# A change to a kernel

A Trainium2 kernel in Tile. Each change is traced through the code before it is run; then its result is given, and at the end why.

## The inputs

From the reference program:

~~~python
D_MODEL = 1024
BATCH = 1
SEQ = 256
DEPTH = 1
N_MIXERS = 4
NORM_EPS = 1e-6
NEG_INF = -1e30
F32 = jnp.float32
MOBA_HEADS = 16
MOBA_HEAD_DIM = D_MODEL // MOBA_HEADS
MOBA_BLOCK = 256
MOBA_TOPK = 3
MOBA_Q_CHUNK = 16
RWKV_HEAD_DIM = 64
RWKV_HEADS = D_MODEL // RWKV_HEAD_DIM
RWKV_DECAY_LORA = 64
RWKV_AAA_LORA = 64
RWKV_GATE_LORA = 160
RWKV_GN_EPS = 64e-5
RWKV_N_MIX = 6
SSD_D_INNER = 2 * D_MODEL
SSD_HEAD_DIM = 64
SSD_HEADS = SSD_D_INNER // SSD_HEAD_DIM
SSD_GROUPS = 4
SSD_STATE = 128
SSD_CONV = 4
SSD_CHUNK = 128
SSD_CONV_DIM = SSD_D_INNER + 2 * SSD_GROUPS * SSD_STATE
SSD_IN_DIM = SSD_D_INNER + SSD_CONV_DIM + SSD_HEADS
SSD_NORM_EPS = 1e-5
CONF_KERNEL = 31
CONF_LN_EPS = 1e-5
D_FF = 2816
FFN_CONV = 3
HEAD_DIM = 64
N_SB_HEADS = 8
N_FOX_HEADS = 8
SB_WIDTH = N_SB_HEADS * HEAD_DIM
FOX_WIDTH = N_FOX_HEADS * HEAD_DIM
MIX_WIDTH = SB_WIDTH + FOX_WIDTH
IN_WIDTH = 3 * SB_WIDTH + 3 * FOX_WIDTH + N_FOX_HEADS
BLOCK_Q = 128
N_MOD = 9
EPS = 1e-6
def setup_inputs(seed=0):
    out = dict(first_inputs(seed))
    for name, value in second_inputs(seed + 1).items():
        if name != "x":
            out[name + "_2"] = value
    return out
def setup_inputs(seed=0):
    import zlib
    import numpy as np
    out = dict(_drawn_inputs(seed))
    spreads = {}
    factors = {'norm_mix': 6.647,
     'norm_ffn': 3.605,
     'ffn_conv_b': 6.878,
     'b_mod_2': 3.667,
     'g_ffn1_2': 6.365,
     'g_mix_2': 4.587,
     'g_q_2': 8.0,
     'g_k_2': 8.0,
     'g_ffn2_2': 7.975}
    for name, (base, spread) in spreads.items():
        noise = np.random.default_rng([zlib.crc32(name.encode()), seed]).standard_normal(out[name].shape)
        drawn = base * np.exp(spread * noise) if base else spread * noise
        out[name] = jnp.asarray(drawn.astype(out[name].dtype))
    for name, factor in factors.items():
        out[name] = (out[name] * factor).astype(out[name].dtype)
    return out
~~~

## The kernel

This version passes the check below.

~~~python
from contextlib import ExitStack
import numpy as np
import concourse.bass as bass
import concourse.tile as tile
from concourse import mybir
from concourse.masks import make_identity
from concourse._compat import with_exitstack
F32 = mybir.dt.float32
F32R = mybir.dt.float32r
AF = mybir.ActivationFunctionType
ALU = mybir.AluOpType
AX = mybir.AxisListType
P = 128
T = 256
D = 1024
KT = D // P
NJ = 2816 // P
NPAIR = 8
PC = 1024
EPS = 1e-6
BIG = float(2.0**100)
def _stream():
    s = []
    for w in ("a", "b"):
        for p in range(NPAIR):
            s += [(w, "q", p), (w, "k", p)]
            if p == 2:
                s += [(w, "v", i) for i in range(4)]
            if p == V1_AFTER[w]:
                s += [(w, "v", i) for i in range(4, 8)]
        s += [(w, "o", p) for p in range(NPAIR)]
        for f in ("0", "1") if w == "a" else ("2",):
            for j in range(NJ):
                s += [(f, "g", j), (f, "u", j)]
                if j >= LAG:
                    s.append((f, "d", j - LAG))
            s += [(f, "d", j) for j in range(NJ - LAG, NJ)]
    return s
LAG = 3
V1_AFTER = {"a": 7, "b": 7}
PIECES = _stream()
NPIECES = len(PIECES)
PER_LOAD = 2
LOAD_AHEAD = 6
SPLIT_AHEAD = 4
SPLIT_DELAY = 200
FIRST = 4
HALVES = set(PIECES)
SB_FOX = [0, 1, 2, 3, 4, 5, 6, 7]
VEC = {}
_off = 0
for _n, _w in (("nm", 8), ("nf", 8), ("nfin", 8), ("g1", 8), ("gm", 8), ("g2", 8), ("bmod", 72),
               ("gq", 4), ("gk", 4), ("cw0", 44), ("cw1", 44), ("cw2", 44), ("cb", 44), ("bf", 1)):
    VEC[_n] = (_off, _w)
    _off += _w
NVEC = _off
@with_exitstack
def block_kernel(ctx: ExitStack, tc: tile.TileContext, xT, vec, crep, wstream, wf, wmod, out):
    nc = tc.nc
    act, dve, pool, pe = nc.scalar, nc.vector, nc.gpsimd, nc.tensor
    const = ctx.enter_context(tc.tile_pool(name="const", bufs=1))
    work = ctx.enter_context(tc.tile_pool(name="work", bufs=2))
    wpool = ctx.enter_context(tc.tile_pool(name="wpool", bufs=3))
    psum = ctx.enter_context(tc.tile_pool(name="psum", bufs=2, space=bass.MemoryType.PSUM))
    uid = [0]
    def nm(s):
        uid[0] += 1
        return f"{s}_{uid[0]}"
    def ctile(shape, name, dt=F32):
        return const.tile(shape, dt, tag=name, name=name)
    def small(tag, shape, bufs=2):
        return work.tile(shape, F32, tag=tag, name=nm(tag), bufs=bufs)
    def dense_bank():
        return psum.tile([P, 512], F32, tag="dense", name=nm("dense"), bufs=2)
    def side_bank():
        return psum.tile([P, 512], F32, tag="side", name=nm("side"), bufs=2)
    def acc_bank(i):
        return psum.tile([P, 512], F32, tag=f"acc{i}", name=nm("acc"), bufs=1)
    def wt(n=512):
        return work.tile([P, 512], F32, tag="w", name=nm("w"), bufs=7)[:, 0:n]
    def pt(n=384):
        return work.tile([P, 384], F32R, tag="pt", name=nm("pt"), bufs=8)[:, 0:n]
    def f32(ap):
        return ap.bitcast(F32)
    def mm(o, lhsT, rhs, start=False, stop=False):
        tc.keep_in_program_order(pe.matmul(o, lhsT, rhs, start=start, stop=stop, skip_group_check=True))
    def mm3(o, sh, sl, mh, ml, start=False, stop=False):
        mm(o, sh, mh, start=start)
        mm(o, sh, ml)
        mm(o, sl, mh, stop=stop)
    def transpose(o, i):
        n = i.shape[0]
        tc.keep_in_program_order(pe.transpose(o, i, ident[0:n, 0:n]))
    side = []
    def later(n, fn):
        side.append([n, fn])
    def step(n):
        for t in side:
            t[0] -= n
        while True:
            due = [t for t in side if t[0] <= 0]
            if not due:
                return
            side.remove(due[0])
            due[0][1]()
    def hurry():
        step(max(1, min(t[0] for t in side)))
    vecs = ctile([P, NVEC], "vecs")
    x = ctile([P, KT, T], "x")
    nc.sync.dma_start(vecs[:, 0:8], vec[:, 0:8])
    nc.sync.dma_start(x[:, 0:2], xT[:, 0:2])
    def vcol(name, i=0, n=1):
        o = VEC[name][0] + i
        return vecs[:, o : o + n]
    index_of = {pc: i for i, pc in enumerate(PIECES)}
    raw, hi, lo = {}, {}, {}
    state = {"loaded": 0, "split": 0}
    def first_load(t, n):
        for h in (0, PC // 2):
            for o in (h, h + PC):
                nc.sync.dma_start(t[:, o : o + PC // 2], wstream[:, n * PC + o : n * PC + o + PC // 2])
            if n == 0 and h == 0:
                nc.sync.dma_start(x[:, 2:4], xT[:, 2:4])
                nc.sync.dma_start(x[:, 4:8], xT[:, 4:8])
    def load_to(i):
        while state["loaded"] <= min(i, NPIECES - 1):
            n = state["loaded"]
            k = min(PER_LOAD, NPIECES - n)
            t = wpool.tile([P, PER_LOAD * PC], F32, tag="w32", name=nm("w32"), bufs=4)
            if n < FIRST:
                first_load(t, n)
            else:
                nc.sync.dma_start(t[:, : k * PC], wstream[:, n * PC : (n + k) * PC])
            for i_ in range(k):
                raw[PIECES[n + i_]] = t[:, i_ * PC : (i_ + 1) * PC]
            state["loaded"] += k
    def split_to(i):
        while state["split"] <= min(i, NPIECES - 1):
            pc = PIECES[state["split"]]
            load_to(state["split"])
            pr = tc.cur_priority
            n = 2 if state["split"] < FIRST or pc in HALVES else 1
            tc.cur_priority = pr + SPLIT_DELAY * (state["split"] >= FIRST)
            h = wpool.tile([P, PC], F32R, tag="wh", name=nm("wh"), bufs=6)
            l = wpool.tile([P, PC], F32R, tag="wl", name=nm("wl"), bufs=6)
            for c in (slice(i_ * PC // n, (i_ + 1) * PC // n) for i_ in range(n)):
                act.copy(h[:, c], raw[pc][:, c])
                dve.tensor_tensor(out=l[:, c], in0=raw[pc][:, c], in1=f32(h[:, c]), op=ALU.subtract)
            tc.cur_priority = pr
            hi[pc], lo[pc] = h, l
            state["split"] += 1
    def weights(pc):
        i = index_of[pc]
        load_to(i + LOAD_AHEAD)
        split_to(i + SPLIT_AHEAD)
        return hi[pc], lo[pc]
    load_to(3)
    nc.sync.dma_start(vecs[:, 8:NVEC], vec[:, 8:NVEC])
    wfs = ctile([P, KT, 8], "wfs")
    act.dma_start(wfs, wf)
    def big(tag, dt):
        return const.tile([P, 1536], dt, tag=tag, name=nm(tag), bufs=1)
    vh, vl = [None, None], [None, None]
    def v_alloc():
        for i in range(2):
            for lst, tag in ((vh, "va" if i == 0 else "vb"), (vl, "vc" if i == 0 else "vd")):
                lst[i] = big(tag, F32R).rearrange("p (t a f) -> p t a f", t=2, a=4)
                pool.memset(f32(lst[i][:, :, :, 64:128]), 0.0)
    ident = ctile([P, P], "ident")
    make_identity(nc, ident)
    identr = ctile([P, P], "identr", F32R)
    dve.tensor_copy(identr, ident)
    ones = ctile([P, P], "ones")
    pool.memset(ones, 1.0)
    mhalf = ctile([P, 8], "mhalf")
    pool.memset(mhalf, -0.5)
    cmask = ctile([P, T], "cmask")
    pool.memset(cmask, 0.0)
    pool.affine_select(out=cmask[:, P:T], in_=cmask[:, P:T], compare_op=ALU.is_ge,
                       fill=BIG, base=0, pattern=[[-1, P]], channel_multiplier=1)
    tmp = wt(P)
    pool.memset(tmp, 0.0)
    pool.affine_select(out=tmp, in_=tmp, compare_op=ALU.is_gt,
                       fill=-BIG, base=0, pattern=[[1, P]], channel_multiplier=-1)
    smask = ctile([P, P], "smask", F32R)
    dve.tensor_copy(smask, tmp)
    tmp2 = wt(T)
    pool.memset(tmp2, -1.0)
    pool.affine_select(out=tmp2[:, 0:P], in_=tmp2[:, 0:P], compare_op=ALU.is_ge,
                       fill=0.0, base=0, pattern=[[-1, P]], channel_multiplier=1)
    ntri = ctile([P, T], "ntri", F32R)
    dve.tensor_copy(ntri, tmp2)
    ctri = ctile([P, P], "ctri")
    pool.memset(ctri, 1.0)
    pool.affine_select(out=ctri, in_=ctri, compare_op=ALU.is_ge,
                       fill=0.0, base=0, pattern=[[1, P]], channel_multiplier=-1)
    hsel = ctile([P, 2], "hsel")
    pool.memset(hsel, 1.0)
    pool.affine_select(out=hsel[:, 0:1], in_=hsel[:, 0:1], compare_op=ALU.is_ge,
                       fill=0.0, base=63, pattern=[[0, 1]], channel_multiplier=-1)
    pool.affine_select(out=hsel[:, 1:2], in_=hsel[:, 1:2], compare_op=ALU.is_ge,
                       fill=0.0, base=-64, pattern=[[0, 1]], channel_multiplier=1)
    tmp3 = wt(8)
    pool.memset(tmp3, 0.0)
    for b in (0, -32):
        pool.affine_select(out=tmp3, in_=tmp3, compare_op=ALU.not_equal, fill=1.0, base=b,
                           pattern=[[-1, 8]], channel_multiplier=1)
    fsel = ctile([P, 8], "fsel", F32R)
    dve.tensor_copy(fsel, tmp3)
    ftr = ctile([P, T], "ftr", F32R)
    pool.memset(f32(ftr), 0.0)
    lf40 = ctile([P, 2, 40], "lf40")
    pool.memset(lf40, 0.0)
    gf2 = ctile([P, KT, 2], "gf2")
    pool.memset(gf2[:, :, 0], 1.0)
    pool.tensor_tensor(out=gf2[:, :, 1], in0=vcol("nfin", 0, 8), in1=vcol("nfin", 0, 8), op=ALU.mult)
    hh = ctile([P, KT, T + 2], "hh", F32R)
    hl = ctile([P, KT, T + 2], "hl", F32R)
    osto = ctile([P, 2, NPAIR, T], "osto", F32R)
    modacc = ctile([P, 72], "modacc")
    mod = ctile([P, 72], "mod")
    cst = {}
    mstate = {"loaded": 0, "done": 0}
    def mod_start(limit):
        mstate["limit"] = limit
        cst["c"] = big("vd", F32)[:, 0:D]
        act.dma_start(cst["c"], crep)
        act.activation(cst["c"], cst["c"], AF.Silu)
    def mod_load(to):
        while mstate["loaded"] < min(to, mstate["limit"]):
            i = mstate["loaded"]
            raw[("m", i)] = big(("va", "vb", "vc")[i % 3], F32)[:, 0:D]
            nc.sync.dma_start(raw[("m", i)], wmod[:, i])
            mstate["loaded"] += 1
    def mod_steps(j, j0, j1, total):
        if not j0 <= j <= j1:
            return
        n = j1 - j0 + 1
        for _ in range((j - j0 + 1) * total // n - (j - j0) * total // n):
            i = mstate["done"]
            mod_load(i + 3)
            tc.keep_in_program_order(
                dve.scalar_tensor_tensor(out=raw[("m", i)], in0=raw[("m", i)], scalar=1.0, in1=cst["c"],
                                         op0=ALU.mult, op1=ALU.mult, accum_out=modacc[:, i : i + 1]))
            mstate["done"] += 1
    def mod_vectors(s, gname):
        o = 24 * s
        dve.tensor_tensor(out=mod[:, o : o + 16], in0=modacc[:, o : o + 16],
                          in1=vcol("bmod", o, 16), op=ALU.add)
        a = ctile([P, 8], f"ga{s}")
        dve.scalar_tensor_tensor(out=a, in0=mod[:, o + 8 : o + 16], scalar=1.0, in1=vcol(gname, 0, 8),
                                 op0=ALU.add, op1=ALU.mult)
        return a, mod[:, o : o + 8]
    def mod_gate(s, f):
        o = 24 * s + 16
        dve.tensor_tensor(out=mod[:, o : o + 8], in0=modacc[:, o : o + 8],
                          in1=vcol("bmod", o, 8), op=ALU.add)
        g = ctile([P, 8], f"gate{s}")
        dve.tensor_scalar(g, mod[:, o : o + 8], 1.0, f, op0=ALU.add, op1=ALU.mult)
        return g
    def rstd(s):
        u = small("nu", [P, 2])
        dve.tensor_scalar(u, s, 1.0 / D, EPS, op0=ALU.mult, op1=ALU.add)
        r = small("nr", [P, 2])
        pool.tensor_tensor(out=r, in0=u, in1=mhalf[:, 0:2], op=ALU.pow)
        return r
    def spread_start(rs):
        dg = wt(T).rearrange("p (i q) -> p i q", i=2)
        for i in range(2):
            dve.tensor_scalar(dg[:, i], ones, rs[:, i : i + 1], None, op0=ALU.mult)
        return dg
    def spread_end(dg):
        r = side_bank()
        for i in range(2):
            transpose(r[:, i * P : (i + 1) * P], dg[:, i])
        row = small("row", [P, T])
        act.copy(row, r[:, 0:T])
        return row
    def raw_tile(k, g):
        act.activation(hh[:, k, 0:T], x[:, k], AF.Copy, scale=g[:, k : k + 1])
        dve.scalar_tensor_tensor(out=hl[:, k, 0:T], in0=x[:, k], scalar=g[:, k : k + 1],
                                 in1=f32(hh[:, k, 0:T]), op0=ALU.mult, op1=ALU.subtract)
    def apply_norm(row, g, shift):
        for k in range(KT):
            t = wt(T)
            dve.scalar_tensor_tensor(out=t, in0=x[:, k], scalar=g[:, k : k + 1], in1=row,
                                     op0=ALU.mult, op1=ALU.mult)
            if shift is None:
                act.copy(hh[:, k, 0:T], t)
                dve.tensor_tensor(out=hl[:, k, 0:T], in0=t, in1=f32(hh[:, k, 0:T]), op=ALU.subtract)
            else:
                act.activation(hh[:, k, 0:T], t, AF.Identity, bias=shift[:, k : k + 1])
                dve.scalar_tensor_tensor(out=hl[:, k, 0:T], in0=t, scalar=shift[:, k : k + 1],
                                         in1=f32(hh[:, k, 0:T]), op0=ALU.add, op1=ALU.subtract)
    def begin(g, shift, units, final_g=None, wait=22, then=None):
        n = T if shift is None else T + 2
        if shift is not None:
            for i in range(2):
                act.copy(hh[:, :, T + i], shift)
                dve.tensor_tensor(out=hl[:, :, T + i], in0=shift, in1=f32(hh[:, :, T + i]), op=ALU.subtract)
        sb = side_bank()
        rows_, sq = [], []
        if final_g is None:
            total = wt(T)
            act.activation(total, x[:, 0], AF.Square)
            for k in range(1, KT):
                q = wt(T)
                act.activation(q, x[:, k], AF.Square)
                pool.tensor_tensor(out=total, in0=total, in1=q, op=ALU.add)
        def tiny(k):
            q = wt(T)
            act.activation(q, x[:, k], AF.Square)
            sq.append(q)
        def sums():
            if final_g is None:
                for i in range(2):
                    mm(sb[:, i : i + 1], total[:, i * P : (i + 1) * P], ones[:, 0:1], start=(i == 0), stop=True)
                cst["r"] = rstd(sb[:, 0:2])
                dg = spread_start(cst["r"])
                later(7, lambda: finish(dg, None))
                return
            s1 = sb[:, 0:4].rearrange("p (i n) -> p i n", i=2)
            r1 = rstd(s1[:, :, 0])
            u2 = small("u2", [P, 2], 1)
            dve.tensor_tensor(out=u2, in0=r1, in1=r1, op=ALU.mult)
            dve.tensor_tensor(out=u2, in0=s1[:, :, 1], in1=u2, op=ALU.mult)
            r2 = rstd(u2)
            r12 = small("r12", [P, 2], 1)
            dve.tensor_tensor(out=r12, in0=r2, in1=r1, op=ALU.mult)
            dg = spread_start(r12)
            later(14, lambda: finish(dg, spread_start(r1)))
        def finish(dg, dg1):
            rows_.append(spread_end(dg))
            if dg1 is not None:
                rows_.append(spread_end(dg1))
        if final_g is None:
            later(wait, sums)
        us, banks = [], []
        for i, unit in enumerate(units):
            bs = [acc_bank(2 * i), acc_bank(2 * i + 1)] if i < 2 else [dense_bank(), dense_bank()]
            ws = [weights(pc) for pc in unit]
            for k in range(KT):
                if final_g is not None and i == 0:
                    tiny(k)
                c = slice(k * P, (k + 1) * P)
                for s in range(2):
                    mm3(bs[s][:, 0:n], ws[s][0][:, c], ws[s][1][:, c], hh[:, k, 0:n], hl[:, k, 0:n],
                        start=(k == 0), stop=(k == KT - 1))
                if final_g is not None and i == 0 and k > 0:
                    for kk in (k - 1, k) if k == KT - 1 else (k - 1,):
                        for t in range(2):
                            mm(sb[:, 2 * t : 2 * t + 2], sq[kk][:, t * P : (t + 1) * P], gf2[:, kk],
                               start=(kk == 0 and t == 0), stop=(kk == KT - 1))
                step(2)
            if final_g is not None and i == 0:
                sums()
            banks.append(bs)
            if then is not None and i > 0:
                while not rows_:
                    hurry()
                then(i - 1, banks[i - 1], cst["r"], rows_[0])
        while not rows_:
            hurry()
        if then is not None:
            return banks
        apply_norm(rows_[0], g, shift)
        for bs in banks:
            u = wt()
            for s in range(2):
                h = u[:, s * T : (s + 1) * T]
                dve.tensor_tensor(out=h, in0=bs[s][:, 0:T], in1=rows_[0], op=ALU.mult)
                if shift is not None:
                    c = small("wsh", [P, 1])
                    dve.tensor_copy(c, bs[s][:, T : T + 1])
                    act.activation(h, h, AF.Identity, bias=c)
            us.append(u)
        if final_g is not None:
            cst["row"] = rows_[1]
        return us
    def add_to_x(acc, gate, then=None):
        for m in range(KT):
            a = acc[m // 2][:, (m % 2) * T : (m % 2) * T + T]
            if gate is None:
                dve.tensor_tensor(out=x[:, m], in0=a, in1=x[:, m], op=ALU.add)
            else:
                dve.scalar_tensor_tensor(out=x[:, m], in0=a, scalar=gate[:, m : m + 1], in1=x[:, m],
                                         op0=ALU.mult, op1=ALU.add)
            if m % 2:
                then(m - 1)
                then(m)
    def proj_back(acc, pc, ah, al, first, last):
        wh, wl = weights(pc)
        for m in range(KT):
            o = acc[m // 2][:, (m % 2) * T : (m % 2) * T + T]
            c = slice(m * P, (m + 1) * P)
            mm3(o, wh[:, c], wl[:, c], ah, al, start=(first and m % 2 == 0), stop=last)
            step(1)
    def one_tile(b, s, pc):
        wh, wl = weights(pc)
        for k in range(KT):
            c = slice(k * P, (k + 1) * P)
            mm3(b[:, s * T : (s + 1) * T], wh[:, c], wl[:, c], hh[:, k, 0:T], hl[:, k, 0:T],
                start=(k == 0 and s == 0), stop=(k == KT - 1))
            step(1)
    def two_tiles(b, pa, pb):
        one_tile(b, 0, pa)
        one_tile(b, 1, pb)
    def ffn(f, g, shift, per_unit, final_g=None):
        us = begin(g, shift, [((f, "g", j), (f, "u", j)) for j in range(3)], final_g)
        pend = {}
        for j in range(NJ):
            if j < len(us):
                b = us[j]
            else:
                b = side_bank() if j % 2 else dense_bank()
                two_tiles(b, (f, "g", j), (f, "u", j))
            w = wt()
            sg, a = w[:, 0:T], w[:, T : 2 * T]
            ah, al = pt(T), pt(T)
            if f == "0":
                cc = wt().rearrange("p (s t) -> p s t", s=2)
                for s in range(2):
                    act.activation(cc[:, s], b[:, s * T : (s + 1) * T], AF.Identity,
                                   bias=vcol("cb", s * NJ + j), scale=vcol("cw2", s * NJ + j))
                for s in range(2):
                    for tap in (1, 2):
                        dve.scalar_tensor_tensor(
                            out=cc[:, s, tap:], in0=b[:, s * T : (s + 1) * T - tap],
                            scalar=vcol(f"cw{2 - tap}", s * NJ + j), in1=cc[:, s, tap:],
                            op0=ALU.mult, op1=ALU.add)
                act.activation(sg, cc[:, 0], AF.Silu)
                dve.tensor_tensor(out=a, in0=sg, in1=cc[:, 1], op=ALU.mult)
            else:
                act.activation(sg, b[:, 0:T], AF.Silu)
                dve.tensor_tensor(out=a, in0=b[:, T : 2 * T], in1=sg, op=ALU.mult)
            act.copy(ah, a)
            dve.tensor_tensor(out=al, in0=a, in1=f32(ah), op=ALU.subtract)
            per_unit(j)
            pend[j] = (ah, al)
            if j == LAG:
                acc = [acc_bank(i) for i in range(4)]
            if j >= LAG:
                proj_back(acc, (f, "d", j - LAG), *pend.pop(j - LAG), first=(j == LAG), last=False)
        for j in range(NJ - LAG, NJ):
            proj_back(acc, (f, "d", j), *pend.pop(j), first=False, last=(j == NJ - 1))
        return acc
    def v_chunk(w, c, rt=None):
        bs = [side_bank(), side_bank() if c == 0 and w == "a" else dense_bank()]
        for i in range(4):
            wh, wl = weights((w, "v", 4 * c + i))
            for t in range(2):
                b = bs[t]
                tk = slice(t * P, (t + 1) * P)
                for k in (2 * i, 2 * i + 1):
                    r = slice((k % 2) * 512, (k % 2) * 512 + 512)
                    mm(b, hh[:, k, tk], wh[:, r], start=(k == 0))
                    mm(b, hh[:, k, tk], wl[:, r])
                    mm(b, hl[:, k, tk], wh[:, r], stop=(k == KT - 1))
                    step(2)
        for t in range(2):
            src = bs[t].rearrange("p (a s f) -> p a s f", a=4, s=2)
            oh, ol = (v[c][:, t].rearrange("p a (s f) -> p a s f", s=3)[:, :, 0:3:2] for v in (vh, vl))
            if rt is None:
                act.copy(oh, src)
                dve.tensor_tensor(out=ol, in0=src, in1=f32(oh), op=ALU.subtract)
            else:
                act.activation(oh, src, AF.Copy, scale=rt[:, t : t + 1])
                for i in range(2):
                    dve.scalar_tensor_tensor(out=ol[:, :, i], in0=src[:, :, i], scalar=rt[:, t : t + 1],
                                             in1=f32(oh[:, :, i]), op0=ALU.mult, op1=ALU.subtract)
    def qk_tiles():
        return (work.tile([P, 2, T], F32R, tag="qkh", name=nm("qkh"), bufs=2),
                work.tile([P, 2, T], F32R, tag="qkl", name=nm("qkl"), bufs=2))
    def qk_plain(b, scale, done):
        qh, ql = qk_tiles()
        act.activation(qh[:, 0], b[:, 0:T], AF.Copy, scale=scale)
        act.copy(qh[:, 1], b[:, T : 2 * T])
        dve.scalar_tensor_tensor(out=ql[:, 0], in0=b[:, 0:T], scalar=scale, in1=f32(qh[:, 0]),
                                 op0=ALU.mult, op1=ALU.subtract)
        dve.tensor_tensor(out=ql[:, 1], in0=b[:, T : 2 * T], in1=f32(qh[:, 1]), op=ALU.subtract)
        later(8, lambda: done((qh, ql)))
    def qk_rows(bs, rowq, n_steps, done):
        u = wt()
        n = 512 // len(bs)
        for i, b in enumerate(bs):
            dve.tensor_tensor(out=u[:, i * n : (i + 1) * n], in0=b[:, 0:n], in1=rowq[:, i * n : (i + 1) * n], op=ALU.mult)
        qh, ql = qk_tiles()
        qf, lf = (t.rearrange("p a b -> p (a b)") for t in (qh, ql))
        act.copy(qf, u)
        dve.tensor_tensor(out=lf, in0=u, in1=f32(qf), op=ALU.subtract)
        later(n_steps, lambda: done((qh, ql)))
    def qk_normed(b, fp, gq, gk, done):
        qk = work.tile([P, 512], F32, tag="qk32", name=nm("qk32"), bufs=1)
        sq = work.tile([P, 512], F32, tag="qsq", name=nm("qsq"), bufs=1)
        act.activation(sq, b, AF.Square)
        act.copy(qk, b)
        def sums():
            s = side_bank()
            for c in range(4):
                mm(s[:, 2 * c : 2 * c + 2], sq[:, c * P : (c + 1) * P], hsel, start=(c == 0), stop=True)
            u = small("hu", [P, 8])
            dve.tensor_scalar(u, s[:, 0:8], 1.0 / 64, EPS, op0=ALU.mult, op1=ALU.add)
            r = small("hr", [P, 8])
            pool.tensor_tensor(out=r, in0=u, in1=mhalf, op=ALU.pow)
            re = sq.rearrange("p (c f) -> p c f", c=8)
            dve.tensor_copy(re, r.unsqueeze(2).to_broadcast([P, 8, 64]))
            later(11, lambda: finish(re))
        def finish(re):
            rb = side_bank()
            for c in range(4):
                transpose(rb[:, c * P : (c + 1) * P], re[:, 2 * c : 2 * c + 2].rearrange("p a b -> p (a b)"))
            for i, g in ((0, gq), (1, gk)):
                dve.scalar_tensor_tensor(out=qk[:, i * T : (i + 1) * T], in0=qk[:, i * T : (i + 1) * T],
                                         scalar=g[:, fp : fp + 1], in1=rb[:, i * T : (i + 1) * T],
                                         op0=ALU.mult, op1=ALU.mult)
            qh, ql = qk_tiles()
            qf, lf = (t.rearrange("p a b -> p (a b)") for t in (qh, ql))
            act.copy(qf, qk)
            dve.tensor_tensor(out=lf, in0=qk, in1=f32(qf), op=ALU.subtract)
            later(8, lambda: done((qh, ql)))
        later(6, sums)
    def rows(s):
        return slice(64 * s, 64 * s + 64)
    att = {"n": 0, "late": False}
    def score_bank():
        if att["late"]:
            return dense_bank()
        att["n"] += 1
        return acc_bank(att["n"] % 4)
    def prob_bank():
        if att["late"]:
            return side_bank()
        att["n"] += 1
        return acc_bank(att["n"] % 4)
    def softmax_scores(qk):
        qh, ql = qk
        bs = [score_bank(), score_bank()]
        for t, (o, n) in enumerate(((0, P), (P, T))):
            tk = slice(t * P, (t + 1) * P)
            for i, (sq, sk) in enumerate(((qh, qh), (qh, ql), (ql, qh))):
                for s in range(2):
                    r = rows(s)
                    mm(bs[s][:, o : o + n], sq[r, 0, tk], sk[r, 1, 0:n], start=(t == 0 and i == 0), stop=(i == 2))
        return bs
    def softmax_probs(b, fq=None, fk=None):
        if fk is not None:
            mm(b[:, 0:P], fk, ftr[:, 0:P])
            mm(b[:, P:384], fk, ftr[:, 0:T], stop=True)
        sm = work.tile([P, 384], F32, tag="pr", name=nm("pr"), bufs=4)
        mn = small("mn", [P, 2], 4)
        for t, (o, n) in enumerate(((0, P), (P, T))):
            dve.tensor_tensor_reduce(sm[:, o : o + n], b[:, o : o + n], cmask[:, T - n : T], 1.0, 3.0e38,
                                     ALU.add, ALU.min, mn[:, t : t + 1])
        if fq is not None:
            mz = small("mz", [P, 2], 4)
            pool.tensor_tensor(out=mz, in0=mn, in1=fq, op=ALU.subtract)
            mn = small("mn2", [P, 2], 4)
            pool.tensor_tensor(out=mn, in0=mz, in1=fq, op=ALU.add)
        sums = small("sums", [P, 2], 4)
        for t, (o, n) in enumerate(((0, P), (P, T))):
            act.activation(sm[:, o : o + n], sm[:, o : o + n], AF.Exp, bias=mn[:, t : t + 1], scale=-1.0,
                           accum_out=sums[:, t : t + 1])
        rs = small("rs", [P, 2], 4)
        dve.reciprocal(rs, sums)
        for t, (o, n) in enumerate(((0, P), (P, T))):
            dve.tensor_scalar(sm[:, o : o + n], sm[:, o : o + n], rs[:, t : t + 1], None, op0=ALU.mult)
        return sm
    def split384(src):
        ph, pl = pt(), pt()
        act.copy(ph, src)
        dve.tensor_tensor(out=pl, in0=src, in1=f32(ph), op=ALU.subtract)
        return ph, pl
    def probs_transposed(prs):
        bs = [prob_bank() for _ in prs]
        for b, pr in zip(bs, prs):
            for i in range(3):
                transpose(b[:, i * P : (i + 1) * P], pr[:, i * P : (i + 1) * P])
        return [split384(b[:, 0:384]) for b in bs]
    def stick_scores(qk):
        qh, ql = qk
        bs = [score_bank(), score_bank()]
        for t, (o, n, q0) in enumerate(((0, T, 0), (T, P, P))):
            tk = slice(t * P, (t + 1) * P)
            for i, (sk, sq) in enumerate(((qh, qh), (qh, ql), (ql, qh))):
                for s in range(2):
                    r = rows(s)
                    mm(bs[s][:, o : o + n], sk[r, 1, tk], sq[r, 0, q0:T], start=(t == 0 and i == 0))
        out_ = []
        for b in bs:
            mm(b[:, 0:P], identr, smask)
            mm(b[:, T:384], identr, smask)
        for b in bs:
            az = wt(384)
            act.activation(az, b[:, 0:384], AF.Abs)
            act.activation(az, az, AF.Exp, scale=-1.0)
            act.activation(az, az, AF.Ln, bias=1.0)
            dve.scalar_tensor_tensor(out=az, in0=b[:, 0:384], scalar=0.0, in1=az, op0=ALU.max, op1=ALU.add)
            sh, sl = (work.tile([P, 384], F32R, tag="sp", name=nm("sp"), bufs=4) for _ in range(2))
            act.copy(sh, az)
            dve.tensor_tensor(out=sl, in0=az, in1=f32(sh), op=ALU.subtract)
            out_.append((b, (sh, sl)))
        return out_
    def stick_weights(scs):
        for b, v in scs:
            for u in v:
                mm(b[:, 0:384], ntri[:, 0:P], u)
                mm(b[:, P : 2 * P], ntri[:, P : 2 * P], u[:, T:384], stop=(u is v[1]))
        out_ = []
        for b, _ in scs:
            w = wt(384)
            act.activation(w, b[:, 0:384], AF.Exp)
            out_.append(split384(w))
        return out_
    def attend(pts, pair):
        c, a = pair // 4, pair % 4
        b = side_bank()
        for s, (ph, pl) in enumerate(pts):
            cs = slice(64 * s, 64 * s + 128)
            mm3(b[:, 0:T], vh[c][:, 0, a, cs], vl[c][:, 0, a, cs], ph[:, 0:T], pl[:, 0:T], start=(s == 0))
            mm3(b[:, P:T], vh[c][:, 1, a, cs], vl[c][:, 1, a, cs], ph[:, T:384], pl[:, T:384], stop=(s == 1))
        oh, ol = osto[:, 0, pair], osto[:, 1, pair]
        act.copy(oh, b[:, 0:T])
        dve.tensor_tensor(out=ol, in0=b[:, 0:T], in1=f32(oh), op=ALU.subtract)
    def attention(w, g, shift, qk_fn, score_fn, prob_fn, wait, have, extra=None):
        att["late"] = False
        ready, busy, scored, done = {}, [], set(), set()
        have.discard("v0")
        have.discard("v1")
        def launch():
            p = len(scored)
            if busy or p not in ready:
                return
            if not have.issuperset(wait[p][1]) or (p >= 6 and not att["late"]):
                later(2, launch)
                return
            qk = ready.pop(p)
            busy.append(p)
            sc = score_fn(p, qk)
            scored.add(p)
            later(wait[p][0], lambda: middle(p, sc))
        def middle(p, sc):
            pts = prob_fn(p, sc)
            later(wait[p][2], lambda: last(p, pts))
            busy.pop()
            launch()
        def last(p, pts):
            if f"v{p // 4}" not in have:
                later(4, lambda: last(p, pts))
                return
            attend(pts, p)
            done.add(p)
        def chain(p, b):
            while p >= 2 and p - 2 not in scored:
                hurry()
            qk_fn(p, b, lambda qk: (ready.update({p: qk}), launch()))
        units = [((w, "q", p), (w, "k", p)) for p in range(3)]
        if w == "a":
            def take(i, banks, r_, row):
                if i == 0:
                    rowq = work.tile([P, 512], F32, tag="qk32", name="rowq", bufs=1)
                    act.activation(rowq[:, 0:T], row, AF.Copy, scale=-0.125)
                    act.copy(rowq[:, T : 2 * T], row)
                    cst["rowq"] = rowq
                chain(i, banks)
            us = begin(g, shift, units, wait=33, then=take)
            r = cst["r"]
        else:
            us, r = begin(g, shift, units), None
            for p in range(2):
                chain(p, us[p])
        v_chunk(w, 0, r)
        have.add("v0")
        if extra is not None:
            extra()
        for p in range(2, NPAIR):
            if p < len(us):
                b = us[p]
            else:
                b = dense_bank()
                two_tiles(b, (w, "q", p), (w, "k", p))
                b = [b] if w == "a" else b
            chain(p, b)
            if p == V1_AFTER[w]:
                v_chunk(w, 1, r)
                have.add("v1")
        while 5 not in scored or busy:
            hurry()
        att["late"] = True
        acc = [acc_bank(i) for i in range(4)]
        for o in range(NPAIR):
            while o not in done:
                hurry()
            proj_back(acc, (w, "o", o), osto[:, 0, o], osto[:, 1, o], first=(o == 0), last=(o == 7))
        return acc
    def moba(g):
        return attention(
            "a", g, None,
            lambda p, bs, done: qk_rows(bs, cst["rowq"], 18 if p < 2 else 8, done),
            lambda p, qk: [softmax_probs(b) for b in softmax_scores(qk)],
            lambda p, prs: probs_transposed(prs),
            [(15, (), 8)] * NPAIR, set())
    def forget_prefix(fq, ready):
        wfh = work.tile([P, KT, 8], F32R, tag="wfh", name="wfh", bufs=1)
        wfl = work.tile([P, KT, 8], F32R, tag="wfl", name="wfl", bufs=1)
        act.copy(wfh, wfs)
        dve.tensor_tensor(out=wfl, in0=wfs, in1=f32(wfh), op=ALU.subtract)
        b = dense_bank()
        for k in range(KT):
            mm3(b[0:8, 0:T], wfh[:, k], wfl[:, k], hh[:, k, 0:T], hl[:, k, 0:T], start=(k == 0), stop=(k == KT - 1))
        y = small("row", [P, T])[0:8]
        e = wt(T)[0:8]
        bf = vcol("bf")[0:8]
        act.activation(e, b[0:8, 0:T], AF.Abs, bias=bf)
        dve.tensor_scalar(y, b[0:8, 0:T], bf, 0.0, op0=ALU.add, op1=ALU.min)
        act.activation(e, e, AF.Exp, scale=-1.0)
        act.activation(e, e, AF.Ln, bias=1.0)
        dve.tensor_tensor(out=y, in0=y, in1=e, op=ALU.subtract)
        def turn():
            t = side_bank()
            for i in range(2):
                transpose(t[:, 8 * i : 8 * i + 8], y[:, i * P : (i + 1) * P])
            for c in (0, 32):
                dve.tensor_copy(lf40[:, :, c : c + 8], t[:, 0:16].rearrange("p (i h) -> p i h", i=2))
            later(4, cumulate)
        def cumulate():
            f = side_bank()
            mm(f[:, 0:8], ctri, lf40[:, 0, 0:8], start=True, stop=True)
            mm(f[:, 8:16], ones, lf40[:, 0, 0:8])
            mm(f[:, 8:16], ctri, lf40[:, 1, 0:8], stop=True)
            dve.tensor_copy(fq.rearrange("p i h -> p (i h)"), f[:, 0:16])
            g = side_bank()
            mm(g[0:40, 0:P], lf40[:, 0], ctri, start=True)
            mm(g[0:40, P:T], lf40[:, 0], ones)
            mm(g[0:40, P:T], lf40[:, 1], ctri, stop=True)
            th = work.tile([40, T], F32R, tag="fth", name="fth", bufs=1)
            act.copy(th, g[0:40, 0:T])
            act.copy(ftr[0:8], g[0:8, 0:T])
            dve.tensor_tensor(out=ftr[32:40], in0=g[32:40, 0:T], in1=f32(th[32:40]), op=ALU.subtract)
            later(5, ready)
        later(12, turn)
    def mixer(g, shift):
        gq = ctile([P, 4], "gqs")
        dve.tensor_scalar(gq, vcol("gq", 0, 4), -0.125, None, op0=ALU.mult)
        gk = vcol("gk", 0, 4)
        fq = small("fq", [P, 2, 8], 1)
        have = set()
        def qk_fn(p, b, done):
            h = SB_FOX[p]
            if h < 4:
                qk_plain(b, 0.125, done)
            else:
                qk_normed(b, h - 4, gq, gk, done)
        def score_fn(p, qk):
            h = SB_FOX[p]
            if h < 4:
                return stick_scores(qk)
            bs = softmax_scores(qk)
            hs = [2 * (h - 4) + s for s in range(2)]
            return [softmax_probs(bs[s], fq[:, :, hs[s]], fsel[:, hs[s] : hs[s] + 1].to_broadcast([P, P]))
                    for s in range(2)]
        def prob_fn(p, sc):
            return stick_weights(sc) if SB_FOX[p] < 4 else probs_transposed(sc)
        wait = [(18, (), 10) if h < 4 else (18, ("f",), 8) for h in SB_FOX]
        return attention("b", g, shift, qk_fn, score_fn, prob_fn, wait, have,
                         lambda: forget_prefix(fq, lambda: have.add("f")))
    split_to(FIRST - 1)
    for k in range(KT):
        raw_tile(k, vcol("nm", 0, 8))
    v_alloc()
    acc = moba(vcol("nm", 0, 8))
    add_to_x(acc, None, lambda m: raw_tile(m, vcol("nf", 0, 8)))
    mod_start(64)
    acc = ffn("0", vcol("nf", 0, 8), None, lambda j: mod_steps(j, 2, 18, 16))
    ga, shift = mod_vectors(0, "g1")
    gfg = ctile([P, 8], "gfg")
    dve.tensor_tensor(out=gfg, in0=ga, in1=vcol("nfin", 0, 8), op=ALU.mult)
    add_to_x(acc, None, lambda m: raw_tile(m, gfg))
    def unit_of_ffn1(j):
        mod_steps(j, 3, 21, 48)
        if 4 <= j < 4 + KT:
            dve.scalar_tensor_tensor(out=x[:, j - 4], in0=x[:, j - 4], scalar=vcol("nfin", j - 4), in1=cst["row"],
                                     op0=ALU.mult, op1=ALU.mult)
    acc = ffn("1", gfg, shift, unit_of_ffn1, vcol("nfin", 0, 8))
    gate = mod_gate(0, 0.5)
    ga, shift = mod_vectors(1, "gm")
    add_to_x(acc, gate, lambda m: raw_tile(m, ga))
    v_alloc()
    tc.keep_in_program_order(act.preload_act_table_set("natural_log_exp_and_others"))
    acc = mixer(ga, shift)
    gate = mod_gate(1, 1.0)
    ga2, shift = mod_vectors(2, "g2")
    add_to_x(acc, gate, lambda m: raw_tile(m, ga2))
    mod_start(72)
    acc = ffn("2", ga2, shift, lambda j: mod_steps(j, 3, 18, 8))
    gate = mod_gate(2, 0.5)
    add_to_x(acc, gate, lambda m: nc.sync.dma_start(out[:, m - 1 : m + 1], x[:, m - 1 : m + 1]) if m % 2 else None)
def _feat(v):
    return np.ascontiguousarray(v.reshape(-1, P).T)
def _cols(w, c0):
    return w[:, c0 : c0 + P].reshape(KT, P, P).transpose(1, 0, 2).reshape(P, PC)
def layout(inputs):
    g = {k: np.asarray(v) for k, v in inputs.items()}
    xT = np.ascontiguousarray(g["x"][0].T.reshape(KT, P, T).transpose(1, 0, 2))
    cw = g["ffn_conv_w"][0]
    bf = np.zeros((P, 1), np.float32)
    bf[0:8, 0] = g["b_f_2"][0]
    vec = np.concatenate(
        [_feat(g["norm_mix"][0]), _feat(g["norm_ffn"][0]), _feat(g["norm_final"]), _feat(g["g_ffn1_2"][0]),
         _feat(g["g_mix_2"][0]), _feat(g["g_ffn2_2"][0]), _feat(g["b_mod_2"][0]), _feat(g["g_q_2"][0].reshape(-1)),
         _feat(g["g_k_2"][0].reshape(-1)), _feat(cw[0]), _feat(cw[1]), _feat(cw[2]), _feat(g["ffn_conv_b"][0]), bf],
        axis=1)
    crep = np.ascontiguousarray(np.broadcast_to(g["c_2"][0], (P, D)))
    wqkv, wo = g["moba_w_qkv"][0], g["moba_w_o"][0]
    win, wo2 = g["w_in_2"][0], g["w_o_2"][0]
    up0 = g["ffn_w_up"][0]
    ff = {
        "0": (up0[:, : NJ * P], up0[:, NJ * P :], g["ffn_w_down"][0]),
        "1": (g["w1_gate_2"][0], g["w1_up_2"][0], g["w1_down_2"][0]),
        "2": (g["w2_gate_2"][0], g["w2_up_2"][0], g["w2_down_2"][0]),
    }
    def vpiece(w, c0, i):
        return w[2 * i * P : (2 * i + 2) * P, c0 : c0 + 512].reshape(2, P, 512).transpose(1, 0, 2).reshape(P, PC)
    def vcol(h):
        return 1024 + h * P if h < 4 else 2560 + (h - 4) * P
    def piece(pc):
        w, kind, i = pc
        if w == "a":
            if kind == "v":
                return vpiece(wqkv, 2 * D + 512 * (i // 4), i % 4)
            if kind == "o":
                return wo[i * P : (i + 1) * P]
            return _cols(wqkv, (0 if kind == "q" else D) + i * P)
        if w == "b":
            if kind == "v":
                hs = SB_FOX[4 * (i // 4) : 4 * (i // 4) + 4]
                return vpiece(np.concatenate([win[:, vcol(h) : vcol(h) + P] for h in hs], axis=1), 0, i % 4)
            h = SB_FOX[i]
            if kind == "o":
                return wo2[h * P : (h + 1) * P]
            base = (0 if kind == "q" else 512) + (h * P if h < 4 else 1536 + (h - 4) * P)
            return _cols(win, base)
        gate, up, down = ff[w]
        if kind == "d":
            return down[i * P : (i + 1) * P]
        return _cols(gate if kind == "g" else up, i * P)
    ws = np.empty((P, NPIECES * PC), np.float32)
    for n, pc in enumerate(PIECES):
        ws[:, n * PC : (n + 1) * PC] = piece(pc)
    wf = np.ascontiguousarray(win[:, 3072:3080].reshape(KT, P, 8).transpose(1, 0, 2))
    wmod = np.ascontiguousarray(g["w_mod_2"][0].T.reshape(72, P, D).transpose(1, 0, 2))
    return {"xT": xT, "vec": np.ascontiguousarray(vec), "crep": crep, "wstream": ws, "wf": wf, "wmod": wmod}
def kernel(**inputs):
    import concourse.bacc as _bacc
    import concourse.tile as _tile
    from concourse import mybir as _mybir
    from concourse.bass_utils import run_bass_kernel_spmd as _run
    nc = _bacc.Bacc("TRN2", target_bir_lowering=False, num_devices=1)
    arrays, args = {}, []
    for name, a in layout(inputs).items():
        arrays[f"in_{name}_dram"] = a
        args.append(nc.dram_tensor(f"in_{name}_dram", a.shape, _mybir.dt.from_np(a.dtype), kind="ExternalInput").ap())
    args.append(nc.dram_tensor("out_0_dram", (P, KT, T), _mybir.dt.float32, kind="ExternalOutput").ap())
    with _tile.TileContext(nc) as tc:
        block_kernel(tc, *args)
    r = _run(nc, [arrays], core_ids=[0])
    got = r.results[0]["out_0_dram"]
    return np.ascontiguousarray(got.transpose(2, 1, 0).reshape(1, T, D))
~~~

## The check

Each version is built for the chip and then run in the instruction-level simulator with its race detector on. The run must end, and the outputs must be finite and agree with the reference within bounds. A version can fail by a data race, a semaphore race, a deadlock, NaN or inf, wrong values, a read of memory that it has not written, or a refusal by the build. The simulator fills memory that was never written with NaN and refuses most reads of bytes that still belong to an earlier tile. Tile gives a tile its slot at its first write; tiles of one tag take their slots in the order in which the code first writes them, while other ready work may be reordered; a deadlock over slots is found when the kernel is built.

## Change 1, to the kernel above

~~~diff
--- before.py
+++ after.py
@@ -58,6 +58,15 @@
 def block_kernel(ctx: ExitStack, tc: tile.TileContext, xT, vec, crep, wstream, wf, wmod, out):
     nc = tc.nc
     act, dve, pool, pe = nc.scalar, nc.vector, nc.gpsimd, nc.tensor
+    class InOrder:
+        def __init__(self, engine):
+            self.engine = engine
+        def __getattr__(self, name):
+            f = getattr(self.engine, name)
+            if name == "dma_start":
+                return f
+            return lambda *a, **k: tc.keep_in_program_order(f(*a, **k))
+    act, dve = InOrder(act), InOrder(dve)
     const = ctx.enter_context(tc.tile_pool(name="const", bufs=1))
     work = ctx.enter_context(tc.tile_pool(name="work", bufs=2))
     wpool = ctx.enter_context(tc.tile_pool(name="wpool", bufs=3))
~~~

### Trace

1. The diff has one hunk. It defines `InOrder` and rebinds `act, dve = InOrder(act), InOrder(dve)`. Every ScalarE and VectorE call except `dma_start` now goes through `tc.keep_in_program_order`. `pool`, `pe` and `nc.sync` are untouched. No shape, tag, bufs count, bank or index changes. All tags written by act or dve are affected: `w`, `pt`, `wh`, `wl`, `sp`, `pr`, `qkh`, `qk32`, `row`.

2. Do all wrapped calls return something the builder accepts? `activation`, `copy` and `tensor_tensor` return an instruction, as `mm` relies on for matmul. Two sites wrap twice: `tc.keep_in_program_order(dve.scalar_tensor_tensor(... accum_out=...))` in `mod_steps` and `tc.keep_in_program_order(act.preload_act_table_set(...))`. The outer call receives the return value of the inner `keep_in_program_order`. That function's source is not printed, so this stays open. A None return could stop the build.

3. Added ordering edges point from earlier to later traced instructions, as data edges do. A cycle needs a backward edge: a tile's first write waits for a slot whose holder has an access traced later, which stands behind the writer on an ordered engine or depends on that write or on work held behind it. Per tag, the question is whether more than `bufs` tiles are live in trace order.

4. `wh`/`wl`, bufs 6. `weights(i)` splits to i+4. In `begin`, `ws = [weights(pc) for pc in unit]` at q0, k0 (indices 0, 1) splits through 5: six live, with matmuls on 0 and 1 traced next. Unit 1 splits through 7, and tiles 2..7 are six. In `ffn`, with LAG 3, the first six pieces are g0,u0..g2,u2, so the counts match. Later pieces are consumed in stream order. The side callbacks run by `step` call no `weights`. This fits exactly.

5. `w32`, bufs 4, two pieces each. `load_to(i + 6)` is on the sync queue. At i=2 it loads pieces 8,9 as the fifth tile and needs the slot of pieces 0,1, already split. At i=3 nothing new is needed. At i=4 pieces 10,11 take the slot of 2,3, also split. No backward edge.

6. `w`, bufs 7, in `begin` with `final_g` (ffn "1"). `tiny(k)` allocates `q` for k=0..7. The matmuls on `sq[k-1]` are traced within trip k, so two are live. `sums` allocates `dg`, and `finish` allocates a second. `apply_norm` uses one at a time, then `us` holds 3. In ffn j=0: `us` 3, `w` 1, and `cc` 1 for f "0", giving 5 of 7. Without `final_g`, `total` lives until `sums`, plus one `q`.

7. `pt`, bufs 8, in `ffn`: two per j, popped after LAG 3. At j=3, j=0..3 give 8 live before `proj_back` of j=0. At j=4 the slots of j=0 have readers already traced. In attention, `middle` takes 4 per pair and `last` frees them only once `v{p//4}` is in `have`. Pairs 0 and 1 hold 8 during `v_chunk(w, 0)`. `chain(2)` comes after `have.add("v0")`. The retry of `last` comes within 4 steps, while middle(2) needs at least 8+15.

8. Pairs 4..7 wait for v1, which follows `chain(7)` since `V1_AFTER` is 7. `chain(7)` needs 5 scored, so 4 and 5 hold 8 `pt` tiles. Pair 6 is held by `p >= 6 and not att["late"]`. `late` is set after `v_chunk(w, 1)`. Then last(4) retries within 4 steps, and middle(6) comes 15 or 18 steps after launch. No ninth tile is requested early.

9. `qkh`, bufs 2. `chain` hurries until `p - 2` is scored, so the score matmuls that read the old tile come first. For p=7, tiles 6 and 7 are both live, which is two. `qk32`/`qsq`, bufs 1, in `qk_normed`: `finish(p)` comes 6+11 steps after chain(p), and `two_tiles` gives only 16 steps. However, chain(p+1) needs p-1 scored, not p. Step 17 is therefore not forced by the count.

10. Following step 9: qk_normed(4) is traced at step 0, sums fires at 6, and finish is due at 17. `step` decrements before firing, so `later(11)` added at step 6 fires at step 17. chain(5) arrives at step 16 and hurries only if pair 3 is unscored. Pair 3 launches after middle(2), and each stick pair holds `busy` for 18 steps against 16 per pair, with pair 3 ready 8 steps after chain(3). Chain(4) itself forces 2 scored. If 2 is launched inside that hurry at step 0, middle(2) and launch(3) come at step 18, after finish(4). For later pairs, chain(p) ends at launch(p-2), and launch(p-1) follows 18 steps later, which is more than 17. `extra()` traces no steps, and launch(2) comes 8 steps after chain(2). Chain(3) is at 16, middle(2) at 26, launch(3) at 26 and chain(4) at 32, with 2 already scored. Chain(5) is at 48 with 3 scored, so there is no hurry. finish(4) is due at 49, after qk_normed(5) is traced.

11. At step 48, `act.activation(sq, b, AF.Square)` of pair 5 needs the `qsq` slot. That slot is freed by finish(4)'s PE transposes, which depend on no work held behind this write, so it clears. `act.copy(qk, b)` of pair 5 needs the single `qk32` slot. Its holder is still read by finish(4)'s `act.copy(qf, qk)`, traced later on ACT. Before the change the scheduler could run that copy first. Now it must follow the blocked copy, which closes a cycle.

12. Forecast: a slot deadlock on `qk32` between pairs 4 and 5 of `mixer`, found at build. The double wrapping of step 2 is an unseen alternative. No race or wrong value arises from added ordering.

Verdict before the run: it deadlocks (chance of passing: 12 in 100).

### Result

The version deadlocked.

~~~text
DeadlockException: Deadlock detected!
Tile vd_1287_8694 (needed by I-8695, InstDMACopy from kernel.py::236) is waiting for a slot of tag 'vd' of pool 'const' (bufs=1); all of that tag's slots are held by vd_965_6856.
Tile vb_1374_9187 (needed by I-9188, InstDMACopy from kernel.py::242) is waiting for a slot of tag 'vb' of pool 'const' (bufs=1); all of that tag's slots are held by vb_964_6854.
Tile vc_1375_9189 (needed by I-9190, InstDMACopy from kernel.py::242) is waiting for a slot of tag 'vc' of pool 'const' (bufs=1); all of that tag's slots are held by vc_963_6852.
Tile va_1376_9191 (needed by I-9192, InstDMACopy from kernel.py::242) is waiting for a slot of tag 'va' of pool 'const' (bufs=1); all of that tag's slots are held by va_962_6850.
Tile w32_1211_8171 (needed by I-8172, InstDMACopy from kernel.py::142) is waiting for a slot of tag 'w32' of pool 'wpool' (bufs=4); all of that tag's slots are held by w32_1112_7680, w32_1130_7792, w32_1159_7943, w32_1194_8096.
Tile qk32_1127_7787 (needed by I-7790, InstTensorCopy from kernel.py::68) is waiting for a slot of tag 'qk32' of pool 'work' (bufs=1); all of that tag's slots are held by qk32_1109_7675.
If the tiles on a line above must be live at the same time, raise bufs= for their tag or give some of them another tag.
  line 872, in kernel: with _tile.TileContext(nc) as tc:
~~~

## Trying a fix

Steps 9 to 11 found it. The `qk32` line fits them: `qk32_1127_7787` is pair 5's tile, I-7790 its wrapped `act.copy(qk, b)`, and `qk32_1109_7675` pair 4's holder with `bufs=1`. A repair must trace `finish` within 16 steps; a second buffer would cost 2 KiB more.

~~~diff
--- before.py
+++ after.py
@@ -528,5 +528,5 @@
             dve.tensor_tensor(out=lf, in0=qk, in1=f32(qf), op=ALU.subtract)
             later(8, lambda: done((qh, ql)))
-        later(6, sums)
+        later(4, sums)
     def rows(s):
         return slice(64 * s, 64 * s + 64)
~~~

The finish of each normed pair is now due 4 + 11 = 15 steps after its chain, and `two_tiles` always supplies 16 before the next one. So every reader of the old `qk32` and `qsq` tiles precedes the next pair's writes on ACT and DVE. No space is added, and the `qkh` count still rests on pair p-2 being scored. The remaining risk is a second slot cycle hidden behind this one, most likely in attention; the counts show none. Chance of passing: 87 in 100.

The patched version passed the check.

The run confirms that tracing `finish` earlier ends the deadlock; it was not run on a chip, and `chain` at pairs 6 and 7 was not tested apart. The patch cures the fault for the check and keeps `InOrder` whole. It gives up two steps of delay before the `sums` matmuls, and its margin is one step of 16. "A repair must trace `finish` within 16 steps" is false: `chain` could instead call `hurry()` until `finish` is traced.

## Why change 1 failed

Rule, from the check and the message: with `bufs=1`, a tile's first write waits until its tag's holder gives up the slot, here until it has no reader left. Once the engine that makes this write is held to program order, each of those readers on that engine has to be traced before that write.

In the original kernel `act` was unpinned, so the scheduler could issue the late copy in `finish` ahead of the blocked one.

On a chip. The build stops while the instructions are being ordered, so no program exists and nothing reaches a chip.

The trace in hindsight. The trace's forecast was right. Step 11 decided it, using step 10's 48 against 49, which holds.

Step 10 has false counts. "launch(2) comes 8 steps after chain(2)": pair 1 stays busy until 12, so the launch is at 12. "middle(2) at 26, launch(3) at 26": both are at 30. "For later pairs, chain(p) ends at launch(p-2)": launch(4) is at 57 and chain(6) at 64, before finish(5) at 65. The overlap recurs there, and at chain(7), 80 against 81. The patched version takes 2 from each finish, so all three now come one step before the next chain.

Step 7 also has a false count, with no effect on the verdict. "Pairs 0 and 1 hold 8 during `v_chunk(w, 0)`": only pair 0 holds its 4 then, since middle(1) comes after that chunk ends, by 1 step in `moba` and by 12 in `mixer`. Step 1's list of "All tags written by act or dve" is incomplete: it leaves out `qsq` and `qkl`, among others, also with no effect on the verdict.

Step 2 left the double wrap open. The patched version keeps it and passed, so the builder accepts it.

To carry over. When a change pins an engine to program order in Tile, check each tag with few bufs. Where the next tile's first write is on that engine and no slot of the tag but the old tile's can come free, every reader of the old tile on that engine must be traced before it, and a reader on another engine must not depend on work held behind that write. Count the `later` delays against the steps between allocations.
